# Reordered transposes, folds, weight splits and last-group work across the engines of a fused Fourier-mixer and MoE kernel

A Trainium2 kernel in raw Bass, reviewed for correctness before it was run.

## The reference

~~~python
import jax, jax.numpy as jnp
from jax import lax
import numpy as np
D_MODEL = 1024
BATCH = 1
SEQ = 4096
DEPTH = 1
N_MIXERS = 2
GRID_W = 64
N_FOURIER_GROUPS = 4
FOURIER_GROUP_DIM = D_MODEL // N_FOURIER_GROUPS
N_HEADS = 16
HEAD_DIM = D_MODEL // N_HEADS
WIN_ROWS = 8
WIN_COLS = 16
N_EXPERTS = 32
N_GROUPS = 4
EXPERTS_PER_GROUP = N_EXPERTS // N_GROUPS
TOP_K = 2
D_EXPERT = D_MODEL // 2
ROUTE_BLOCK = 256
DEEPNORM_ALPHA = (2 * DEPTH) ** 0.25
DEEPNORM_BETA = (8 * DEPTH) ** -0.25
LN_EPS = 1e-5
N_FOURIER_LAYERS = (DEPTH + N_MIXERS - 1) // N_MIXERS
N_NA_LAYERS = DEPTH // N_MIXERS
kernel_name = 'hybrid_fnet_natten_grouped_moe_deepnorm'
def layer_norm(x, g, b):
    xf = x.astype(jnp.float32)
    mu = xf.mean(-1, keepdims=True)
    var = jnp.square(xf - mu).mean(-1, keepdims=True)
    y = (xf - mu) * lax.rsqrt(var + LN_EPS) * g.astype(jnp.float32) + b.astype(jnp.float32)
    return y.astype(x.dtype)
def fourier_mixer(x, w_in, w_out):
    B, S, _ = x.shape
    u = (x @ w_in).reshape(B, S, N_FOURIER_GROUPS, FOURIER_GROUP_DIM)
    f = jnp.fft.fft2(u.astype(jnp.float32), axes=(1, 3), norm='ortho').real
    return f.reshape(B, S, D_MODEL).astype(x.dtype) @ w_out
def neighbourhood_attention_mixer(x, w_qkv, rpb, w_out):
    B, S, _ = x.shape
    rows = S // GRID_W
    kr = min(WIN_ROWS, rows)
    kc = min(WIN_COLS, GRID_W)
    qkv = (x @ w_qkv).reshape(B, S, 3, N_HEADS, HEAD_DIM)
    q = qkv[:, :, 0] * (HEAD_DIM ** -0.5)
    k = qkv[:, :, 1]
    v = qkv[:, :, 2]
    row_start = jnp.clip(jnp.arange(rows) - kr // 2, 0, rows - kr)
    cols = jnp.arange(GRID_W)
    col_start = jnp.clip(cols - kc // 2, 0, GRID_W - kc)
    col_mask = (cols[None, :] >= col_start[:, None]) & (cols[None, :] < col_start[:, None] + kc)
    mask = jnp.broadcast_to(col_mask[:, None, :], (GRID_W, kr, GRID_W)).reshape(GRID_W, kr * GRID_W)
    col_idx = jnp.clip(cols[None, :] - cols[:, None] + WIN_COLS - 1, 0, 2 * WIN_COLS - 2)
    def one_row(r):
        rs = row_start[r]
        q_r = lax.dynamic_slice_in_dim(q, r * GRID_W, GRID_W, axis=1)
        k_r = lax.dynamic_slice_in_dim(k, rs * GRID_W, kr * GRID_W, axis=1)
        v_r = lax.dynamic_slice_in_dim(v, rs * GRID_W, kr * GRID_W, axis=1)
        s = jnp.einsum('bqhd,bkhd->bhqk', q_r, k_r).astype(jnp.float32)
        row_idx = rs + jnp.arange(kr) - r + WIN_ROWS - 1
        bias = rpb[:, row_idx][:, :, col_idx]
        bias = bias.transpose(0, 2, 1, 3).reshape(N_HEADS, GRID_W, kr * GRID_W)
        s = jnp.where(mask, s + bias.astype(jnp.float32), -jnp.inf)
        p = jax.nn.softmax(s, axis=-1).astype(v.dtype)
        return jnp.einsum('bhqk,bkhd->bqhd', p, v_r)
    o = lax.map(one_row, jnp.arange(rows))
    o = o.transpose(1, 0, 2, 3, 4).reshape(B, S, D_MODEL)
    return o @ w_out
def grouped_moe(h, w_router, b_router, w_gate, w_up, w_down):
    B, S, D = h.shape
    T = B * S
    xt = h.reshape(T, D)
    scores = jax.nn.sigmoid((xt @ w_router).astype(jnp.float32))
    sel = (scores + b_router.astype(jnp.float32)).reshape(T, N_GROUPS, EXPERTS_PER_GROUP)
    group_score = lax.top_k(sel, TOP_K)[0].sum(-1)
    group = jnp.argmax(group_score, axis=-1)
    in_group = jnp.take_along_axis(sel, group[:, None, None], axis=1)[:, 0]
    _, local = lax.top_k(in_group, TOP_K)
    expert_idx = group[:, None] * EXPERTS_PER_GROUP + local
    gate = jnp.take_along_axis(scores, expert_idx, axis=1)
    gate = gate / gate.sum(-1, keepdims=True)
    A = T * TOP_K
    flat_e = expert_idx.reshape(A)
    order = jnp.argsort(flat_e, stable=True)
    sorted_e = flat_e[order]
    sorted_tok = order // TOP_K
    sorted_gate = gate.reshape(A)[order]
    counts = jnp.bincount(flat_e, length=N_EXPERTS)
    padded = (counts + ROUTE_BLOCK - 1) // ROUTE_BLOCK * ROUTE_BLOCK
    pad_end = jnp.cumsum(padded)
    pad_start = pad_end - padded
    seg_start = jnp.cumsum(counts) - counts
    dest = pad_start[sorted_e] + jnp.arange(A) - seg_start[sorted_e]
    n_blocks = -(-A // ROUTE_BLOCK) + N_EXPERTS
    P = n_blocks * ROUTE_BLOCK
    slot_tok = jnp.full((P,), T, jnp.int32).at[dest].set(sorted_tok.astype(jnp.int32))
    x_pad = jnp.concatenate([xt, jnp.zeros((1, D), xt.dtype)], axis=0)
    xs = x_pad[slot_tok].reshape(n_blocks, ROUTE_BLOCK, D)
    block_expert = jnp.minimum(
        jnp.searchsorted(pad_end, jnp.arange(n_blocks) * ROUTE_BLOCK, side='right'), N_EXPERTS - 1)
    def expert_block(args):
        xb, e = args
        hb = jax.nn.silu(xb @ w_gate[e]) * (xb @ w_up[e])
        return hb @ w_down[e]
    ys = lax.map(expert_block, (xs, block_expert)).reshape(P, D)
    contrib = ys[dest] * sorted_gate[:, None].astype(ys.dtype)
    out = jax.ops.segment_sum(contrib, sorted_tok, num_segments=T)
    return out.reshape(B, S, D)
def setup_inputs(seed: int = 0) -> dict:
    key = jax.random.key(seed)
    ks = jax.random.split(key, 14)
    f32 = jnp.float32
    def nrm(k, shape, scale):
        return jax.random.normal(k, shape, f32) * scale
    d_inv = D_MODEL ** -0.5
    return {
        'x': nrm(ks[0], (BATCH, SEQ, D_MODEL), 1.0),
        'fourier_w_in': nrm(ks[1], (N_FOURIER_LAYERS, D_MODEL, D_MODEL), d_inv),
        'fourier_w_out': nrm(ks[2], (N_FOURIER_LAYERS, D_MODEL, D_MODEL), d_inv * DEEPNORM_BETA),
        'na_w_qkv': nrm(ks[3], (N_NA_LAYERS, D_MODEL, 3 * D_MODEL), d_inv),
        'na_rpb': nrm(ks[4], (N_NA_LAYERS, N_HEADS, 2 * WIN_ROWS - 1, 2 * WIN_COLS - 1), 0.02),
        'na_w_out': nrm(ks[5], (N_NA_LAYERS, D_MODEL, D_MODEL), d_inv * DEEPNORM_BETA),
        'router_w': nrm(ks[6], (D_MODEL, N_EXPERTS), d_inv),
        'router_b': nrm(ks[7], (N_EXPERTS,), 0.01),
        'expert_w_gate': nrm(ks[8], (DEPTH, N_EXPERTS, D_MODEL, D_EXPERT), d_inv),
        'expert_w_up': nrm(ks[9], (DEPTH, N_EXPERTS, D_MODEL, D_EXPERT), d_inv),
        'expert_w_down': nrm(ks[10], (DEPTH, N_EXPERTS, D_EXPERT, D_MODEL), D_EXPERT ** -0.5 * DEEPNORM_BETA),
        'ln_g': 1.0 + nrm(ks[11], (DEPTH, 2, D_MODEL), 0.02),
        'ln_b': nrm(ks[12], (DEPTH, 2, D_MODEL), 0.02),
    }
def reference(x, fourier_w_in, fourier_w_out, na_w_qkv, na_rpb, na_w_out, router_w, router_b,
              expert_w_gate, expert_w_up, expert_w_down, ln_g, ln_b):
    for i in range(DEPTH):
        j = i // N_MIXERS
        if i % N_MIXERS == 0:
            y = fourier_mixer(x, fourier_w_in[j], fourier_w_out[j])
        else:
            y = neighbourhood_attention_mixer(x, na_w_qkv[j], na_rpb[j], na_w_out[j])
        x = layer_norm(DEEPNORM_ALPHA * x + y, ln_g[i, 0], ln_b[i, 0])
        y = grouped_moe(x, router_w, router_b, expert_w_gate[i], expert_w_up[i], expert_w_down[i])
        x = layer_norm(DEEPNORM_ALPHA * x + y, ln_g[i, 1], ln_b[i, 1])
    return x
_drawn_inputs = setup_inputs
def setup_inputs(seed=0):
    import zlib
    import numpy as np
    out = dict(_drawn_inputs(seed))
    spreads = {}
    factors = {}
    for name, (base, spread) in spreads.items():
        noise = np.random.default_rng([zlib.crc32(name.encode()), seed]).standard_normal(out[name].shape)
        drawn = base * np.exp(spread * noise) if base else spread * noise
        out[name] = __import__('jax').numpy.asarray(drawn.astype(out[name].dtype))
    for name, factor in factors.items():
        out[name] = (out[name] * factor).astype(out[name].dtype)
    return out
~~~

## The kernel before

This version passed the check below.

Parts that the change does not touch are left out, as marked.

~~~python
from contextlib import ExitStack
import numpy as np
import concourse.bass as bass
from concourse import mybir
P = 128
S, D = 4096, 1024
N2 = S // P
GROUP_DIM = 256
NG = D // GROUP_DIM
CH = D // P
HALF = 512
E, EG, EPG = 32, 4, 8
F = 512
FC = F // P
PAIRS = P // 2
GROUPS = PAIRS // 4
TILES = S // P
RANKS = S
BLOCKS = RANKS // P
LANE_BITS = P.bit_length() - 1
ENTRY_BITS = (E * BLOCKS).bit_length() - 1
MAX_TILES = 2 * TILES + 2 * E
SLOTS = 4
PIECES, GU_PIECES = 12, 8
FB = 8
LB = 4
ARENA = 16512
ALPHA = 2.0 ** 0.25
EPS = 1e-5
# ... lines 30 to 32 left out
ALU = mybir.AluOpType
ACT = mybir.ActivationFunctionType
AX = mybir.AxisListType.X
ds = bass.ds
def shape_constants():
# ... lines 38 to 75 left out
    first = np.tile(EPG - np.arange(EPG), EG)[None, :] * np.ones((P, 1))
# ... lines 77 to 93 left out
PASSES = ((0, 0), (0, 1), (1, 0))
# ... lines 95 to 105 left out
def jobs_odd(j):
    return (j + 1) // 2
def is_first(g, n=1):
    return isinstance(g, int) and g < n
def s2_base(g):
# ... lines 111 to 123 left out
def trunk_kernel(nc, x, w_in, w_out, router_w, router_b, w_gate, w_up, w_down, ln_g, ln_b,
                 consts, const_at, m2, row_of, out):
    yd = nc.dram_tensor("first_stage", [P, N2, D], F32).ap()
    hd = nc.dram_tensor("h_rows", [S + P, D], F32).ap()
    lists = nc.dram_tensor("expert_lists", [P * E * BLOCKS, 2], I32).ap()
    acc = nc.dram_tensor("sums", [S + P, D], F32).ap()
    with ExitStack() as ctx:
# ... lines 131 to 140 left out
        def sem(name):
            return ctx.enter_context(nc.semaphore(name))
        A = [at("a_hi", 0, CH * D, F32R), at("a_lo", 32, CH * D, F32R)]
        B = [at("b_hi", 64, CH * D, F32R), at("b_lo", 96, CH * D, F32R)]
        A, B = ([v.rearrange("p (c n) -> p c n", c=CH) for v in w] for w in (A, B))
# ... lines 146 to 228 left out
        T = T_t.rearrange("p (m g d) -> p m g d", m=2, g=NG)
# ... lines 230 to 237 left out
        pairs = [ctx.enter_context(nc.psum_tensor(f"ps{i}", [P, D], F32)) for i in range(4)]
# ... lines 239 to 284 left out
        JOB_TR = 18
        JOB_S1 = JOB_TR + 18
        JOB_END = JOB_S1 + 2 * N2
        STEPS = N2 // 4
        B_JOBS, AB_JOBS = 2 * CH, 4 * CH
# ... lines 290 to 324 left out
        EARLY, LATE = ((), (4, 5)), ((0, 1, 2, 3), (6, 7))
# ... lines 326 to 328 left out
        def expert_tiles(eng, tile):
            def expert(i, b, last=False):
                lo = eng.value_load(tstart[0:1, ds(2 * i + b, 1)], min_val=0, max_val=MAX_TILES)
                hi = eng.value_load(tstart[0:1, ds(2 * i + b + 1, 1)], min_val=2, max_val=MAX_TILES)
# ... lines 333 to 344 left out
        def _(sp):
# ... lines 346 to 349 left out
            for g in range(NG):
                sp.dma_start(w_out_s[:, 2 * g:2 * g + 2, :], w_out_v[:, 2 * g:2 * g + 2, :]
                             ).then_inc(wo_in[g], 16)
            sp.dma_start(w_in_s, w_in.rearrange("(c p) n -> p c n", p=P)).then_inc(wi_in, 16)
            x_v = x.rearrange("(p n) d -> p n d", n=N2)
            def load_x(i, b):
# ... lines 356 to 359 left out
            sp.dma_start(rowix[:, :], row_of).then_inc(ix_in, 16)
            sp.dma_start(rb[:, :], bcast(router_b, P)).then_inc(rb_in, 16)
            sp.wait_ge(pad_made, 1)
            sp.dma_start(lists.rearrange("(p e r) w -> p e (r w)", p=P, e=E),
# ... lines 364 to 396 left out
            load_m2(1, 1)
            sp.dma_start(rwv, router_w.rearrange("(c p) e -> p c e", p=P)).then_inc(rb_in, 16)
            for b in range(2):
                load_group(2 + b, b)
# ... lines 401 to 462 left out
        def _(pe):
# ... lines 464 to 491 left out
            for m in range(2):
                pe.wait_ge(folded_e if m == 0 else folded_o, 3 if m == 0 else 2)
                for g in range(NG):
                    for h in range(2):
# ... lines 496 to 508 left out
            def fold_product(k):
# ... lines 510 to 512 left out
                elif B_JOBS <= k < B_JOBS + 6:
                    n = JOB_END - 6 + k - B_JOBS
                    pe.wait_ge(job_act if n % 2 == 0 else job_dve,
                               jobs_even(n) if n % 2 == 0 else jobs_odd(n))
                elif k >= B_JOBS:
# ... lines 518 to 547 left out
            def second_stage(g, i, b):
                base_j = s2_base(g)
                pe.wait_ge(yt_in[b], 32 * i + 32)
                for jj in range(4):
                    if jj < 2 and not is_first(g, 3):
                        pe.wait_ge(xj_ev, base_j - 1 + jj)
                    elif jj == 3:
                        pe.wait_ge(xj_ev, base_j + 1)
                        pe.wait_ge(xl_ev, 4 * g + 1)
                    for c in range(2):
# ... lines 558 to 564 left out
            def product(g, m, ps, w, free, done, edge_row=False):
                if not is_first(g):
                    pe.wait_ge(free, g)
                for h in range(2):
                    cols = slice(h * HALF, (h + 1) * HALF)
                    if edge_row:
                        for n, (l, r) in enumerate(PASSES):
                            for c in range(CH):
                                nc.tensor.matmul(ps[:, cols], edge[l][:, c, :], A[r][:, c, cols],
                                                 start=(n == 0 and c == 0), stop=False)
                    for n, (l, r) in enumerate(PASSES):
                        for c in range(CH):
                            mm = nc.tensor.matmul(ps[:, cols], xt[l][:, m, c, :], w[r][:, c, cols],
                                                  start=(n == 0 and c == 0 and not edge_row),
                                                  stop=(n == 2 and c == CH - 1))
                mm.then_inc(done, 1)
            def turn_rows(g, b, base_j):
                last = isinstance(g, int) and g >= GROUPS - 2
                for s in range(2):
                    pe.wait_ge(h_ok, 2 * g + 1 + s)
                    for hh in range(2):
                        jj = 2 * s + hh
                        if jj < 3:
                            pe.wait_ge(xj_ev, base_j if last and jj == 0 else base_j - 2 + jj)
                            if not last:
                                pe.wait_ge(xl_ev, 4 * g + 10 + jj)
                        else:
                            pe.wait_ge(xj_ev, base_j + 1)
                        for c in range(4):
                            cc = 4 * hh + c
                            mm = nc.tensor.transpose(turn_bank(jj)[:, c * P:(c + 1) * P],
                                                     rows[:, b, s, cc * P:(cc + 1) * P], ident)
                        mm.then_inc(xj_ps, 1)
            def router(g, base_j):
                if not is_first(g):
                    pe.wait_ge(rk_ev, g)
                for c in range(CH):
                    if c % 4 == 0:
                        pe.wait_ge(xj_ev, base_j + 3 + c // 4)
                    mm = nc.tensor.matmul(psL, rwv[:, c, :], hT[:, c, :, :].rearrange("p s n -> p (s n)"),
                                          start=(c == 0), stop=(c == CH - 1))
                mm.then_inc(lg_ps, 1)
            def turn_scores(g):
                own_wait(pe, sg_ok, g + 1, pe_gate)
                for s in range(2):
                    mm = nc.tensor.transpose(psS[:, s * E:(s + 1) * E], scT[:, s * P:(s + 1) * P],
                                             ident[0:E, 0:E])
                mm.then_inc(st_ps, 1)
            def ranks(g):
                pe.wait_ge(m_ok, g + 1)
                r0, r1, r2 = (psR[:, i * E:(i + 1) * E] for i in range(3))
                nc.tensor.matmul(r0, before, msum[:, 0], start=True, stop=True)
                nc.tensor.matmul(r1, before, msum[:, 1], start=True, stop=False)
                nc.tensor.matmul(r1, ones, msum[:, 0], start=False, stop=True)
                nc.tensor.matmul(r2, ones, msum[:, 0], start=True, stop=False)
                nc.tensor.matmul(r2, ones, msum[:, 1], start=False, stop=True).then_inc(rk_ps, 1)
            def group(g, i, b):
                pe.wait_ge(xj_ev, s2_base(g) + 4)
                pe.wait_ge(xl_ev, 4 * g + 4)
                if is_first(g):
                    pe.wait_ge(edge_ok, 2)
                product(g, 1, psQ, B, q_ev, q_ps, edge_row=is_first(g))
                if not is_first(g, 2):
                    turn_scores(g - 2)
                product(g, 0, psP, A, p_ev, p_ps)
                if not (isinstance(g, int) and g == GROUPS - 1):
                    second_stage(g + 1, i if b == 0 else i + 1, 1 - b)
                if not is_first(g, 2):
                    ranks(g - 2)
                if not is_first(g):
                    turn_rows(g - 1, 1 - b, tr_base(g))
                    router(g - 1, tr_base(g))
            second_stage(0, 0, 0)
            pe.wait_ge(rb_in, 32)
            group(0, 0, 0)
            group(1, 0, 1)
            with pe.Fori(1, GROUPS // 2 - 1) as i:
                for b in range(2):
                    group(2 * i + b, i, b)
            for b in range(2):
                group(GROUPS - 2 + b, GROUPS // 2 - 1, b)
            turn_scores(GROUPS - 2)
            ranks(GROUPS - 2)
            turn_rows(GROUPS - 1, 1, tr_base(GROUPS))
            router(GROUPS - 1, tr_base(GROUPS))
            turn_scores(GROUPS - 1)
            ranks(GROUPS - 1)
            pe.sem_inc(x1_ps, 1)
            pe.sem_inc(y1_ps, 1)
            pe.wait_ge(p_ev, GROUPS)
            pe.wait_ge(q_ev, GROUPS)
            pe.wait_ge(xj_ev, tr_base(GROUPS) + 4)
            pe.wait_ge(tab_ok, 1)
            def turn_x(half, done):
                for c in range(4):
                    mm = nc.tensor.transpose(psX0[:, c * P:(c + 1) * P] if half == 0 else
                                             psX1[:, c * P:(c + 1) * P],
                                             xrow_s[:, 4 * half + c, :], ident)
# ... lines 663 to 668 left out
            def up_or_gate(ps, b, m, lo, hi):
                for n, (l, r) in enumerate(PASSES):
                    for c in range(CH):
                        mm = nc.tensor.matmul(ps, mxT[l][:, c, :],
                                              wgu[b][r][:, m, c, lo:hi],
                                              start=(n == 0 and c == 0), stop=(n == 2 and c == CH - 1))
                return mm
            def tile(t, e, b, lo, kind, last):
                pe.wait_ge(xh_ev, 2 * t + 2)
                pe.wait_ge(xlo_ev, 2 * t + 2)
                pe.wait_ge(wlo_ok, PIECES * e + 4)
                up_or_gate(psG, b, 0, 0, F).then_inc(g_ps, 1)
                pe.wait_ge(wlo_ok, PIECES * e + GU_PIECES)
                up_or_gate(psU[0], b, 1, 0, F // 2).then_inc(ua_ps, 1)
                up_or_gate(psU[1], b, 1, F // 2, F).then_inc(ub_ps, 1)
# ... lines 684 to 693 left out
                for h in range(2):
                    cols = slice(h * HALF, (h + 1) * HALF)
                    for n, (l, r) in enumerate(PASSES):
                        if h == 0 and n != 1:
                            pe.wait_ge(hh_ev if n == 0 else hl_ev, 2 * t + 2)
                        for c in range(FC):
                            mm = nc.tensor.matmul(psY[:, cols], hidT[l][:, c, :],
                                                  wd[r][:, c, cols],
                                                  start=(n == 0 and c == 0),
                                                  stop=(n == 2 and c == FC - 1))
                    mm.then_inc(y0_ps if h == 0 else y1_ps, 1)
            pe.wait_ge(xrow_in, 16)
            turn_x(0, x0_ps)
# ... lines 707 to 709 left out
        def _(act):
            def empty(dst, src, j):
                act.wait_ge(job_ps, j + 1)
                nc.scalar.copy(dst, src).then_inc(job_act, 1)
            def take_hi(k):
                act.wait_ge(ab_ps, k + 1)
                nc.scalar.copy(ab_dst(k, 0), bank[ab_bank(k)]).then_inc(ab_hi, 1)
            for j in range(0, JOB_S1, 2):
                dst = phase0_dst(j)
# ... lines 719 to 723 left out
                        empty(ych[:, b, n % 4 // 2, 0:HALF], bank[s1_bank(n)], JOB_S1 + n)
                    take_hi(2 * i + b)
            for k in range(B_JOBS, AB_JOBS):
                take_hi(k)
            def empty_s2(g):
                for jj in range(4):
                    act.wait_ge(xj_ps, s2_base(g) + jj + 1)
                    for m in range(2):
                        a = nc.scalar.copy(s2_dst(0, m, jj), s2_src(jj)[:, :, :, m, :])
                    a.then_inc(xj_ev, 1)
            def empty_turn(base_j, g):
                for jj in range(4):
                    act.wait_ge(xj_ps, base_j + jj + 1)
                    if jj == 0 and not is_first(g):
                        act.wait_ge(lg_ps, g)
                    hh = jj % 2
                    nc.scalar.copy(hT[:, 4 * hh:4 * hh + 4, jj // 2, :],
                                   turn_bank(jj).rearrange("p (c n) -> p c n", c=4)).then_inc(xj_ev, 1)
            def scores(g):
                act.wait_ge(lg_ps, g + 1)
                if not is_first(g):
                    act.wait_ge(st_ps, g)
                nc.scalar.activation(scT, psL, ACT.Sigmoid).then_inc(sg_ok, 1)
            def group(g, b, last=False):
                if not last:
                    empty_s2(g + 1)
                if not is_first(g):
                    empty_turn(tr_base(g), g - 1)
                    scores(g - 1)
                act.wait_ge(var_ok, g + 1)
                nc.scalar.activation(lnstd[:, 0:2], lnmv[:, 0:2, 1], ACT.Sqrt, bias=eps_c).then_inc(std_ok, 1)
                act.wait_ge(nrm_ok, g + 1)
# ... lines 756 to 759 left out
            empty_s2(0)
            act.wait_ge(xj_ev, 4)
            act.wait_ge(edge_zero, 2)
            nc.scalar.copy(edge[0][:, :, 0], xt[0][:, 1, :, 0].bitcast(F32)).then_inc(edge_read, 1)
            act.wait_ge(edge_read, 1)
            act.wait_ge(xl_ev, 4)
            nc.scalar.copy(xt[0][:, 1, :, 0], zer[:, 0:CH]).then_inc(edge_ok, 1)
            group(0, 0)
            group(1, 1)
# ... lines 769 to 771 left out
            group(GROUPS - 2, 0)
            group(GROUPS - 1, 1, last=True)
            act.wait_ge(p_ps, GROUPS)
            def split(e, j, dst):
                act.wait_ge(wraw_in[j % SLOTS], 16 * (PIECES // SLOTS * e + j // SLOTS + 1))
                nc.scalar.copy(dst, wraw[:, j % SLOTS, :]).then_inc(whi_ok, 1)
            def split_gu(e, b, js):
                for j in js:
                    split(e, j, gu_piece(b, 0, j))
            def turn_x(t):
                for half, ps, done in ((0, psX0, x0_ps), (1, psX1, x1_ps)):
                    act.wait_ge(done, t + 1 + half)
                    nc.scalar.copy(mxT[0][:, 4 * half:4 * half + 4, :].rearrange("p c n -> p (c n)"),
                                   ps).then_inc(xh_ev, 1)
            def tile(t, e, b, lo, kind, last):
                if kind == 0:
                    act.wait_ge(y1_ps, lo + 1)
# ... lines 789 to 798 left out
                turn_x(t + 1)
                if kind < 2 and not last:
                    split_gu(e + 1, 1 - b, LATE[kind])
                act.wait_ge(y0_ps, t + 1)
                entries_there(act, e, b, kind)
                act.wait_ge(y_out, 16 * t + 32)
                nc.scalar.mul(yrow[:, 0:HALF], psY[:, 0:HALF], gate_of(t, b, lo)).then_inc(ya_ok, 1)
            split_gu(0, 0, range(4))
            empty_turn(tr_base(GROUPS), GROUPS - 1)
            scores(GROUPS - 1)
            split_gu(0, 0, range(4, GU_PIECES))
            act.wait_ge(tab_ok, 1)
            turn_x(0)
# ... lines 812 to 821 left out
            def fin(t, b):
                deviation(t, b)
                if not is_first(t):
                    normalize(t - 1, (b - 1) % FB)
            for b in range(FB):
                fin(b, b)
            with act.Fori(1, TILES // FB) as i:
                for b in range(FB):
                    fin(FB * i + b, b)
            normalize(TILES - 1, FB - 1)
        @block.vector
        def _(dve):
            step = Steps(dve, dve_step)
            link = step.link
            nc.vector.memset(eps_c, EPS)
            nc.vector.memset(eps2_c, EPS / ALPHA ** 2)
            nc.vector.memset(base[:, :], 0.0)
            nc.vector.memset(zer, 0.0).then_inc(made, 1)
            dve.wait_ge(wi_in, 16)
            nc.vector.tensor_tensor(foldq[:, 0, :, 1:P], w_in_g[:, :, 1:P],
                                    w_in_g[:, :, GROUP_DIM - 1:P:-1], ALU.add).then_inc(folded_e, 1)
            nc.vector.tensor_copy(foldq[:, 0, :, 0:1], w_in_g[:, :, 0:1]).then_inc(folded_e, 1)
            nc.vector.tensor_copy(midv.rearrange("p c g -> p (c g)").rearrange("p (q o) -> p q o", o=1),
                                  w_in_g[:, :, P:P + 1]).then_inc(folded_e, 1)
            def empty(dst, src, j):
                dve.wait_ge(job_ps, j + 1)
                nc.vector.tensor_copy(dst, src).then_inc(job_dve, 1)
            for j in range(1, JOB_S1, 2):
                dst = phase0_dst(j)
                empty(dst, bank[j % 8][0:dst.shape[0], :], j)
            def take_lo(k):
                dve.wait_ge(ab_hi, k + 1)
                nc.vector.tensor_tensor(ab_dst(k, 1), bank[ab_bank(k)], ab_dst(k, 0).bitcast(F32),
                                        ALU.subtract).then_inc(ab_lo, 1)
            for i in range(STEPS):
                for b in range(2):
                    dve.wait_ge(y1_out[b], 16 * i + 16)
                    for n in range(8 * i + 4 * b + 1, 8 * i + 4 * b + 4, 2):
                        empty(ych[:, b, n % 4 // 2, HALF:D], bank[s1_bank(n)], JOB_S1 + n)
                    take_lo(2 * i + b)
            for b in range(2):
                dve.wait_ge(y1_out[b], 16 * STEPS + 16)
            for k in range(B_JOBS, AB_JOBS):
                take_lo(k)
# ... lines 866 to 868 left out
            def empty_s2(g):
                for jj in range(4):
                    dve.wait_ge(xj_ev, s2_base(g) + jj + 1)
                    for m in range(2):
                        a = nc.vector.tensor_tensor(s2_dst(1, m, jj), s2_src(jj)[:, :, :, m, :],
# ... lines 874 to 880 left out
            def rows_ready(g, b, i):
                dve.wait_ge(q_ps, g + 1)
                dve.wait_ge(rows_in[b], 32 * i + 32)
                nc.vector.scalar_tensor_tensor(rows[:, b, 0, :], rows[:, b, 0, :], ALPHA,
                                               psQ[:, :], ALU.mult, ALU.add)
                nc.vector.scalar_tensor_tensor(rows[:, b, 1, :], rows[:, b, 1, :], ALPHA,
                                               psQ[:, :], ALU.mult, ALU.subtract).then_inc(q_ev, 1)
                dve.wait_ge(p_ps, g + 1)
                dve.wait_ge(q_ev, g + 1)
                for s in range(2):
                    a = nc.vector.tensor_tensor(rows[:, b, s, :], rows[:, b, s, :], psP[:, :], ALU.add)
                a.then_inc(p_ev, 1)
                dve.wait_ge(p_ev, g + 1)
                for s in range(2):
                    a = statistics(rows[:, b, s, :], s)
                a.then_inc(var_ok, 1)
            def rows_finish(g, b):
                dve.wait_ge(std_ok, g + 1)
                link(nc.vector.reciprocal(lnrs[:, 0:2], lnstd[:, 0:2]))
# ... lines 900 to 909 left out
            def choose(g):
# ... lines 911 to 932 left out
                for k in range(2):
                    link(nc.vector.tensor_tensor(grp(onehot[k]), grp(onehot[k]), rep_last(geq, EPG),
                                                 ALU.mult))
                nc.vector.tensor_tensor(msum, onehot[0], onehot[1], ALU.add).then_inc(m_ok, 1)
            def take_ranks(g):
                dve.wait_ge(rk_ps, g + 1)
                link(nc.vector.tensor_tensor(
                    rank, psR[:, 0:2 * E].rearrange("p (s e) -> p s e", s=2),
                    rep_mid(base[:, :], 2), ALU.add))
                nc.vector.tensor_tensor(base[:, :], base[:, :], psR[:, 2 * E:3 * E],
                                        ALU.add).then_inc(rk_ev, 1)
                dve.wait_ge(rk_ev, g + 1)
                link(nc.vector.tensor_tensor(rank, rank, rep_mid(ebase, 2), ALU.add))
            def place(g):
                for k in range(2):
                    link(nc.vector.tensor_tensor(eq, sc, onehot[k], ALU.mult))
                    link(nc.vector.tensor_reduce(gk[:, :, k], eq, AX, ALU.add))
                link(nc.vector.tensor_tensor(gden, gk[:, :, 0], gk[:, :, 1], ALU.add))
                link(nc.vector.tensor_scalar(gden, gden, ALPHA, None, ALU.mult))
                link(nc.vector.reciprocal(gden, gden))
                if not is_first(g):
                    dve.wait_ge(list_out, 64 * g)
                nc.vector.tensor_tensor(paygv[:, :, :, 1].bitcast(F32), gk, rep_last(gden, 2),
                                        ALU.mult).then_inc(gate_ok, 1)
                for k in range(2):
                    link(nc.vector.tensor_tensor(eq, rank, onehot[k], ALU.mult))
                    link(nc.vector.tensor_reduce(
                        destf[:, :, k], eq, AX, ALU.add))
                link(nc.vector.tensor_copy(dint, destf.rearrange("p s k -> p (s k)")))
                link(nc.vector.tensor_scalar(dlane, dint, P - 1, ENTRY_BITS, ALU.bitwise_and,
                                             ALU.logical_shift_left))
                link(nc.vector.tensor_scalar(dint, dint, LANE_BITS, None, ALU.logical_shift_right))
                nc.vector.tensor_tensor(desti[:, :], dint, dlane, ALU.bitwise_or).then_inc(dest_ok, 1)
                dve.wait_ge(dest_ok, g + 1)
            ROWS_STEPS, ROUTE_STEPS = 3, 37
            def group(g, b, i):
                if not is_first(g, 2):
                    step.begin(2 * ROWS_STEPS + (ROUTE_STEPS + ROWS_STEPS) * (g - 2))
                    choose(g - 2)
                if not (isinstance(g, int) and g == GROUPS - 1):
                    empty_s2(g + 1)
                if not is_first(g, 2):
                    take_ranks(g - 2)
                rows_ready(g, b, i)
                if not is_first(g, 2):
                    place(g - 2)
                rows_finish(g, b)
                if not is_first(g, 2):
                    assert step.k == ROUTE_STEPS + ROWS_STEPS, step.k
            empty_s2(0)
            dve.wait_ge(edge_read, 1)
            dve.wait_ge(edge_zero, 2)
            dve.wait_ge(xl_ev, 4)
            nc.vector.tensor_copy(edge[1][:, :, 0], xt[1][:, 1, :, 0].bitcast(F32)).then_inc(edge_read, 1)
            dve.wait_ge(edge_read, 2)
            nc.vector.tensor_copy(xt[1][:, 1, :, 0], zer[:, 0:CH]).then_inc(edge_ok, 1)
            dve.wait_ge(rb_in, 32)
            dve.wait_ge(ln_in, 32)
            group(0, 0, 0)
            group(1, 1, 0)
            with dve.Fori(1, GROUPS // 2 - 1) as i:
                for b in range(2):
                    group(2 * i + b, b, i)
            for b in range(2):
                group(GROUPS - 2 + b, b, GROUPS // 2 - 1)
            def split(e, j, hi, lo):
                dve.wait_ge(whi_ok, PIECES * e + j + 1)
                nc.vector.tensor_tensor(lo, wraw[:, j % SLOTS, :], hi.bitcast(F32),
                                        ALU.subtract).then_inc(wlo_ok, 1)
            def split_gu(e, b, js):
                for j in js:
                    split(e, j, gu_piece(b, 0, j), gu_piece(b, 1, j))
            for n, g in enumerate((GROUPS - 2, GROUPS - 1)):
                choose(g)
                split_gu(0, 0, (0, 1) if n == 0 else (4, 5))
                take_ranks(g)
                place(g)
                if n == 0:
                    split_gu(0, 0, (2, 3))
            link(nc.vector.tensor_tensor(
                cmp, rep_last(base[0:1, :], S // P), rep_mid(steps[0:1, :], E), ALU.is_gt))
            link(nc.vector.tensor_reduce(ntile[0:1, :], cmp, AX, ALU.add))
            link(nc.vector.tensor_scalar_max(ntile[0:1, :], ntile[0:1, :], 2.0))
            nc.vector.memset(cum[0:1, 0:1], 0.0)
            link(nc.vector.tensor_tensor_scan(cum[0:1, 1:E + 1], ntile[0:1, :], zer[0:1, 0:E], 0.0,
                                              ALU.add, ALU.add))
            nc.vector.tensor_copy(tstart[0:1, :], cum[0:1, :]).then_inc(tab_ok, 1)
            dve.wait_ge(tab_ok, 1)
            def turn_x(t):
                for half, ps in ((0, psX0), (1, psX1)):
                    hi, lo = (mxT[n][:, 4 * half:4 * half + 4, :].rearrange("p c n -> p (c n)")
                              for n in range(2))
                    dve.wait_ge(xh_ev, 2 * t + half + 1)
                    nc.vector.tensor_tensor(lo, ps, hi.bitcast(F32), ALU.subtract).then_inc(xlo_ev, 1)
            def tile(t, e, b, lo_t, kind, last):
                if kind == 0:
                    for c in range(FC):
                        split(e, GU_PIECES + c, wd[0][:, c, :], wd[1][:, c, :])
                if kind < 2 and not last:
                    split_gu(e + 1, 1 - b, EARLY[kind])
                for half, done, ok in ((0, ua_ps, hida_ok), (1, ub_ps, hidb_ok)):
                    cols = slice(half * F // 2, (half + 1) * F // 2)
# ... lines 1035 to 1038 left out
                                            ALU.mult).then_inc(ok, 1)
                for half in range(2):
                    hi, lo = (hidT[n][:, 2 * half:2 * half + 2, :].rearrange("p c n -> p (c n)")
                              for n in range(2))
                    dve.wait_ge(hh_ev, 2 * t + half + 1)
                    nc.vector.tensor_tensor(lo, psH[half],
                                            hi.bitcast(F32), ALU.subtract).then_inc(hl_ev, 1)
                turn_x(t + 1)
                if kind < 2 and not last:
                    split_gu(e + 1, 1 - b, LATE[kind])
                dve.wait_ge(y1_ps, t + 2)
                entries_there(dve, e, b, kind)
                dve.wait_ge(y_out, 16 * t + 32)
                nc.vector.tensor_scalar(yrow[:, HALF:D], psY[:, HALF:D], gate_of(t, b, lo_t), None,
                                        ALU.mult).then_inc(yd_ok, 1)
            split_gu(0, 0, (6, 7))
            turn_x(0)
            expert_tiles(dve, tile)
            dve.wait_ge(ln2_in, 32)
            def invert(t, b):
                b %= LB
                dve.wait_ge(fstd_ok, t + 1)
                link(nc.vector.reciprocal(lnrs[:, b:b + 1], lnstd[:, b:b + 1]))
                nc.vector.scalar_tensor_tensor(lnsh[:, b:b + 1], lnmv[:, b, 0:1], -1.0,
                                               lnrs[:, b:b + 1], ALU.mult, ALU.mult).then_inc(fnn_ok, 1)
            def normal(t, i, b):
                dve.wait_ge(fin_in[b], 16 * i + 16)
                statistics(fin_r[:, b, :], b % LB).then_inc(fn_ok, 1)
            def gain(t, b):
                dve.wait_ge(fg_ok, t + 1)
                nc.vector.tensor_tensor(fin_r[:, b, :], fin_r[:, b, :], lng2,
                                        ALU.mult).then_inc(fb_ok, 1)
            def fin(t, i, b):
                step.begin(start + 2 * t if is_first(t) else start + 2 * t - 1)
                normal(t, i, b)
                if not is_first(t):
                    invert(t - 1, (b - 1) % FB)
                if not is_first(t, 2):
                    gain(t - 2, (b - 2) % FB)
            start = step.start + step.k
# ... lines 1079 to 1088 left out
        def _(pool):
            nc.gpsimd.iota(padl.rearrange("p (r w) -> p r w", w=2), [[0, BLOCKS], [0, 2]], base=S,
                           channel_multiplier=1).then_inc(pad_made, 1)
            pool.wait_ge(wi_in, 16)
            nc.gpsimd.memset(foldq[:, 1, :, 0:1], 0.0).then_inc(folded_o, 1)
            nc.gpsimd.tensor_tensor(foldq[:, 1, :, 1:P], w_in_g[:, :, 1:P],
                                    w_in_g[:, :, GROUP_DIM - 1:P:-1], ALU.subtract).then_inc(folded_o, 1)
            def fetch(g, i, b):
                if not is_first(g, 2):
                    pool.wait_ge(xj_ps, tr_base(g - 1) + 4)
                    pool.wait_ge(h_out[b], 64 * i)
# ... lines 1100 to 1107 left out
            def list_tokens(g):
                if not is_first(g):
                    pool.wait_ge(list_out, 64 * g)
                nc.gpsimd.tensor_copy(paygv[:, :, :, 0], rep_last(rowix[:, ds(2 * g, 2)], 2)
                                      ).then_inc(payg_ok, 1)
                pool.wait_ge(payg_ok, g + 1)
                pool.wait_ge(gate_ok, g + 1)
                own_wait(pool, dest_ok, g + 1, pool_gate)
                for s in range(2):
                    for k in range(2):
                        pool.indirect_dma_start(
                            lists, bass.IndirectOffsetOnAxis(ap=desti[:, 2 * s + k:2 * s + k + 1], axis=0),
                            payg[:, 4 * s + 2 * k:4 * s + 2 * k + 2], None).then_inc(list_out, 16)
            def shift(g, b):
                for s in range(2):
                    pool.wait_ge(hg_ok, 2 * g + s + 1)
                    nc.gpsimd.tensor_tensor(rows[:, b, s, :], rows[:, b, s, :], lnb[:, :],
                                            ALU.add).then_inc(h_ok, 1)
                own_wait(pool, h_ok, 2 * g + 2, pool_gate)
                for s in range(2):
                    for dst in (hd, acc):
                        pool.indirect_dma_start(
                            dst, bass.IndirectOffsetOnAxis(ap=rowg[:, 2 * b + s:2 * b + s + 1], axis=0),
                            rows[:, b, s, :], None).then_inc(h_out[b], 16)
            def group(g, b, i):
                if not (is_first(g) or isinstance(g, int) and g == GROUPS - 1):
                    fetch(g + 1, i if b == 0 else i + 1, 1 - b)
                if not is_first(g, 2):
                    list_tokens(g - 2)
                shift(g, b)
            pool.wait_ge(ix_in, 16)
            pool.wait_ge(ab_ps, AB_JOBS)
            pool.wait_ge(ln_in, 32)
            pool.wait_ge(pad_out, 48)
            fetch(0, 0, 0)
            fetch(1, 0, 1)
            group(0, 0, 0)
            group(1, 1, 0)
            with pool.Fori(1, GROUPS // 2 - 1) as i:
                for b in range(2):
                    group(2 * i + b, b, i)
            for b in range(2):
                group(GROUPS - 2 + b, b, GROUPS // 2 - 1)
            list_tokens(GROUPS - 2)
            list_tokens(GROUPS - 1)
# ... lines 1153 to 1166 left out
            def scatter(t):
# ... lines 1168 to 1170 left out
                pool.indirect_dma_start(acc, bass.IndirectOffsetOnAxis(ap=sx[:, 0:1], axis=0),
                                        yrow, None, compute_op=ALU.add).then_inc(y_out, 16)
                own_wait(pool, y_out, 16 * t + 16, pool_gate)
                nc.gpsimd.tensor_copy(sx[:, :], sxn[:, :]).then_inc(sx_ok, 1)
                own_wait(pool, sx_ok, 2 * t + 3, pool_gate)
            def tile(t, e, b, lo, kind, last):
                entries_there(pool, e, b, kind)
                own_wait(pool, x1_ps, t + 1, pool_gate)
# ... lines 1179 to 1191 left out
            pool.indirect_dma_start(acc, bass.IndirectOffsetOnAxis(ap=sx[:, 0:1], axis=0),
                                    yrow, None, compute_op=ALU.add).then_inc(y_out, 16)
            pool.wait_ge(ln2_in, 32)
            def fin(t, b):
                pool.wait_ge(fb_ok, t + 1)
                nc.gpsimd.tensor_tensor(fin_r[:, b, :], fin_r[:, b, :], lnb2,
                                        ALU.add).then_inc(fh_ok, 1)
            with pool.Fori(0, TILES // FB) as i:
                for b in range(FB):
                    fin(FB * i + b, b)
_INS = ["x", "fourier_w_in", "fourier_w_out", "router_w", "router_b",
        "expert_w_gate", "expert_w_up", "expert_w_down", "ln_g", "ln_b"]
def kernel(**inputs):
# ... lines 1205 to 1208 left out
    def declare(name, a):
        arrays[name] = a
        ap[name] = nc.dram_tensor(name, a.shape, mybir.dt.from_np(a.dtype), kind="ExternalInput").ap()
# ... lines 1212 to 1217 left out
    out = nc.dram_tensor("out", (1, S, D), F32, kind="ExternalOutput").ap()
# ... lines 1219 to 1225 left out
~~~

## The change

The change shortens waits at the phase boundaries without altering the arithmetic. Rows of `h` are now transposed column half by column half, so the router product can start on the first four chunks after two evacuations instead of three, and the wait for the router weights moves to the first router call. The vector engine folds `w_in` part-way through the phase-0 evacuations instead of ahead of them. In the last group and the tail, layer-norm completion and the shift run before routing bookkeeping, and most of expert 0's weight splits run after the tile table is published.

~~~diff
--- before.py
+++ after.py
@@ -579,12 +579,13 @@
                                                   stop=(n == 2 and c == CH - 1))
                 mm.then_inc(done, 1)
             def turn_rows(g, b, base_j):
                 last = isinstance(g, int) and g >= GROUPS - 2
-                for s in range(2):
-                    pe.wait_ge(h_ok, 2 * g + 1 + s)
-                    for hh in range(2):
-                        jj = 2 * s + hh
+                for hh in range(2):
+                    for s in range(2):
+                        jj = 2 * hh + s
+                        if hh == 0:
+                            pe.wait_ge(h_ok, 2 * g + 1 + s)
                         if jj < 3:
                             pe.wait_ge(xj_ev, base_j if last and jj == 0 else base_j - 2 + jj)
                             if not last:
                                 pe.wait_ge(xl_ev, 4 * g + 10 + jj)
@@ -595,13 +596,15 @@
                             mm = nc.tensor.transpose(turn_bank(jj)[:, c * P:(c + 1) * P],
                                                      rows[:, b, s, cc * P:(cc + 1) * P], ident)
                         mm.then_inc(xj_ps, 1)
             def router(g, base_j):
-                if not is_first(g):
+                if is_first(g):
+                    pe.wait_ge(rb_in, 32)
+                else:
                     pe.wait_ge(rk_ev, g)
                 for c in range(CH):
                     if c % 4 == 0:
-                        pe.wait_ge(xj_ev, base_j + 3 + c // 4)
+                        pe.wait_ge(xj_ev, base_j + 2 + c // 2)
                     mm = nc.tensor.matmul(psL, rwv[:, c, :], hT[:, c, :, :].rearrange("p s n -> p (s n)"),
                                           start=(c == 0), stop=(c == CH - 1))
                 mm.then_inc(lg_ps, 1)
             def turn_scores(g):
@@ -634,9 +637,8 @@
                 if not is_first(g):
                     turn_rows(g - 1, 1 - b, tr_base(g))
                     router(g - 1, tr_base(g))
             second_stage(0, 0, 0)
-            pe.wait_ge(rb_in, 32)
             group(0, 0, 0)
             group(1, 0, 1)
             with pe.Fori(1, GROUPS // 2 - 1) as i:
                 for b in range(2):
@@ -735,10 +737,10 @@
                 for jj in range(4):
                     act.wait_ge(xj_ps, base_j + jj + 1)
                     if jj == 0 and not is_first(g):
                         act.wait_ge(lg_ps, g)
-                    hh = jj % 2
-                    nc.scalar.copy(hT[:, 4 * hh:4 * hh + 4, jj // 2, :],
+                    hh = jj // 2
+                    nc.scalar.copy(hT[:, 4 * hh:4 * hh + 4, jj % 2, :],
                                    turn_bank(jj).rearrange("p (c n) -> p c n", c=4)).then_inc(xj_ev, 1)
             def scores(g):
                 act.wait_ge(lg_ps, g + 1)
                 if not is_first(g):
@@ -836,18 +838,21 @@
             nc.vector.memset(eps_c, EPS)
             nc.vector.memset(eps2_c, EPS / ALPHA ** 2)
             nc.vector.memset(base[:, :], 0.0)
             nc.vector.memset(zer, 0.0).then_inc(made, 1)
-            dve.wait_ge(wi_in, 16)
-            nc.vector.tensor_tensor(foldq[:, 0, :, 1:P], w_in_g[:, :, 1:P],
-                                    w_in_g[:, :, GROUP_DIM - 1:P:-1], ALU.add).then_inc(folded_e, 1)
-            nc.vector.tensor_copy(foldq[:, 0, :, 0:1], w_in_g[:, :, 0:1]).then_inc(folded_e, 1)
-            nc.vector.tensor_copy(midv.rearrange("p c g -> p (c g)").rearrange("p (q o) -> p q o", o=1),
-                                  w_in_g[:, :, P:P + 1]).then_inc(folded_e, 1)
+            def fold_even():
+                dve.wait_ge(wi_in, 16)
+                nc.vector.tensor_tensor(foldq[:, 0, :, 1:P], w_in_g[:, :, 1:P],
+                                        w_in_g[:, :, GROUP_DIM - 1:P:-1], ALU.add).then_inc(folded_e, 1)
+                nc.vector.tensor_copy(foldq[:, 0, :, 0:1], w_in_g[:, :, 0:1]).then_inc(folded_e, 1)
+                nc.vector.tensor_copy(midv.rearrange("p c g -> p (c g)").rearrange("p (q o) -> p q o", o=1),
+                                      w_in_g[:, :, P:P + 1]).then_inc(folded_e, 1)
             def empty(dst, src, j):
                 dve.wait_ge(job_ps, j + 1)
                 nc.vector.tensor_copy(dst, src).then_inc(job_dve, 1)
             for j in range(1, JOB_S1, 2):
+                if j == 11:
+                    fold_even()
                 dst = phase0_dst(j)
                 empty(dst, bank[j % 8][0:dst.shape[0], :], j)
             def take_lo(k):
                 dve.wait_ge(ab_hi, k + 1)
@@ -973,11 +978,15 @@
                     empty_s2(g + 1)
                 if not is_first(g, 2):
                     take_ranks(g - 2)
                 rows_ready(g, b, i)
+                last = isinstance(g, int) and g == GROUPS - 1
+                if last:
+                    rows_finish(g, b)
                 if not is_first(g, 2):
                     place(g - 2)
-                rows_finish(g, b)
+                if not last:
+                    rows_finish(g, b)
                 if not is_first(g, 2):
                     assert step.k == ROUTE_STEPS + ROWS_STEPS, step.k
             empty_s2(0)
             dve.wait_ge(edge_read, 1)
@@ -1001,15 +1010,14 @@
                                         ALU.subtract).then_inc(wlo_ok, 1)
             def split_gu(e, b, js):
                 for j in js:
                     split(e, j, gu_piece(b, 0, j), gu_piece(b, 1, j))
-            for n, g in enumerate((GROUPS - 2, GROUPS - 1)):
+            for g in (GROUPS - 2, GROUPS - 1):
                 choose(g)
-                split_gu(0, 0, (0, 1) if n == 0 else (4, 5))
+                if g == GROUPS - 1:
+                    split_gu(0, 0, (0, 1))
                 take_ranks(g)
                 place(g)
-                if n == 0:
-                    split_gu(0, 0, (2, 3))
             link(nc.vector.tensor_tensor(
                 cmp, rep_last(base[0:1, :], S // P), rep_mid(steps[0:1, :], E), ALU.is_gt))
             link(nc.vector.tensor_reduce(ntile[0:1, :], cmp, AX, ALU.add))
             link(nc.vector.tensor_scalar_max(ntile[0:1, :], ntile[0:1, :], 2.0))
@@ -1050,9 +1058,9 @@
                 entries_there(dve, e, b, kind)
                 dve.wait_ge(y_out, 16 * t + 32)
                 nc.vector.tensor_scalar(yrow[:, HALF:D], psY[:, HALF:D], gate_of(t, b, lo_t), None,
                                         ALU.mult).then_inc(yd_ok, 1)
-            split_gu(0, 0, (6, 7))
+            split_gu(0, 0, range(2, GU_PIECES))
             turn_x(0)
             expert_tiles(dve, tile)
             dve.wait_ge(ln2_in, 32)
             def invert(t, b):
@@ -1122,20 +1130,26 @@
                 for s in range(2):
                     pool.wait_ge(hg_ok, 2 * g + s + 1)
                     nc.gpsimd.tensor_tensor(rows[:, b, s, :], rows[:, b, s, :], lnb[:, :],
                                             ALU.add).then_inc(h_ok, 1)
+            def store_h(g, b):
                 own_wait(pool, h_ok, 2 * g + 2, pool_gate)
                 for s in range(2):
                     for dst in (hd, acc):
                         pool.indirect_dma_start(
                             dst, bass.IndirectOffsetOnAxis(ap=rowg[:, 2 * b + s:2 * b + s + 1], axis=0),
                             rows[:, b, s, :], None).then_inc(h_out[b], 16)
             def group(g, b, i):
-                if not (is_first(g) or isinstance(g, int) and g == GROUPS - 1):
+                last = isinstance(g, int) and g == GROUPS - 1
+                if not (is_first(g) or last):
                     fetch(g + 1, i if b == 0 else i + 1, 1 - b)
+                if last:
+                    shift(g, b)
                 if not is_first(g, 2):
                     list_tokens(g - 2)
-                shift(g, b)
+                if not last:
+                    shift(g, b)
+                store_h(g, b)
             pool.wait_ge(ix_in, 16)
             pool.wait_ge(ab_ps, AB_JOBS)
             pool.wait_ge(ln_in, 32)
             pool.wait_ge(pad_out, 48)
~~~

## The check

The check is the build for the chip, then a run in the instruction-level simulator with its race detector on. The run must end, and the outputs must be finite and agree with the reference within bounds. The ways it can end:

A. it passes
B. a data race: two accesses to the same memory (SBUF, PSUM or DRAM) that nothing orders, a PSUM bank conflict among them
C. a semaphore race: a wait that different increments can meet, or an increment or clear that is not ordered with a wait and can change what the wait sees
D. deadlock or hang: instructions wait on each other for ever, whether the build finds the cycle, the simulator stops, or the run times out
E. NaN or inf turns up in an output or on the way
F. wrong values: finite, but they differ from the reference by more than the check allows
G. a read of memory that was never written or still holds another tile's data, or an access out of bounds
H. the build refuses the kernel: no space, an operand or instruction that the hardware rules do not allow, or a check of the builder such as low-precision accumulation
I. the chip stops the program with an error

## The review, before the run

**Transposes, `hT`, router.** PE now has `jj = 2 * hh + s`. ACT has `hh = jj // 2` and `jj % 2` as the row set, so the two agree. Chunks 0..3 of `hT` need `jj` 0 and 1, and chunks 4..7 need 2 and 3. The wait `base_j + 2 + c // 2` gives `base_j+2` at c=0 and `base_j+4` at c=4, which is exact. ACT may write chunks 4..7 while PE reads 0..3; those bytes are disjoint. Overwriting `hT` is still held by `act.wait_ge(lg_ps, g)`.

`h_ok` is waited at 2g+1 and then 2g+2 in the `hh == 0` pass. The `hh == 1` pass needs no more.

**Transpose banks.** The waits imply three rotating banks. Second-stage jj 0..3 use X0, X1, X2, X0, and turn jj 0..3 use X1, X2, X0, X1. Bank use follows `jj`, which still runs 0..3, so `base_j - 2 + jj`, `base_j + 1` and `xl_ev 4*g+10+jj` keep their meaning. `xj_ps` and `xj_ev` still rise by four per turn, so `fetch` and `s2_base` still agree.

**`psL`.** This place deserves the least trust, because its placement is not shown. The router may now write `psL` while ACT reads turn bank 2 (X0); before, only bank 3 (X1) could overlap. The PSUM page of the Trainium skill makes that a collision if bank and quadrant are shared. `psP` and `psQ` take four banks and the rotation three, leaving one. `psL` (256 columns), `psS` (64) and `psR` (96) total 416 of 512 columns. The router's `pe.wait_ge(rk_ev, g)` suggests that `psL` shares that last bank with `psR`. Probably safe.

**`rb_in`.** Only the router reads `rwv`, and `router(0)` now waits for 32. Group 0 has its own waits: `yt_in`, `xj_ev`, `xl_ev`, `edge_ok`. SP issues the `rwv` load before `load_group(2, 0)`, so there is no cycle.

**Fold at j == 11.** The index is odd, so the loop reaches it. The job constants place the transposes of folded `w_in` at jobs 18..35, and PE waits `folded_e` 3 there. Jobs 0..17 need evacuations only through job 9 (17 − 8), all before the fold. The `w_in` load shows no wait on DVE. No deadlock. Had those transposes come first, this would hang, but `JOB_TR = 18` says otherwise.

**Last group (15).** DVE runs `rows_finish(15)` before `place(13)`. `rows_finish` needs `std_ok` 16. ACT gets there after `scores(14)`, which needs `router(14)`, which needs `rk_ev` 14. `take_ranks(13)` has already given that. `place(13)` is needed only by `list_tokens(13)`, which Pool runs after `shift(15)`; `shift(15)` needs only `hg_ok`. No cycle. Linked steps still total 40, so the assertion holds and the tail continues from the same count.

**Pool.** `store_h` keeps its `h_ok` 2g+2 wait before the DMAs. The two gated waits stay in the order `dest_ok`, `h_ok`. `h_out` and `list_out` counts are unchanged.

**Splits.** DVE still splits pieces 0..7 in order: 0 and 1 after `choose(15)`, then 2..7 after `tab_ok`. `wlo_ok` still reaches 8 before expert 0's last pieces. ACT splits 0..3 before `scores(15)`, so `choose(15)` is not blocked. Pieces 4 and 5 reuse slots freed by DVE splits 0 and 1; pieces 6 and 7 wait for splits 2 and 3, whose high parts ACT has already made. PE's `turn_x(0)` waits for `tab_ok` and `xrow_in`, besides `p_ev`, `q_ev` and `xj_ev`. Each moved split runs later than before, so none can overwrite a live buffer earlier.

**Numerics and reads.** Router accumulation order is unchanged, and no operand's shape or dtype changes. Every moved read keeps its producer wait.

Chances: A 0.82, B 0.06, C 0.02, D 0.04, E 0.01, F 0.02, G 0.02, H 0.01, I 0.00.

Forecast: A.

## The result

The version passed the check.

## Which parts matter

Each of these was run through the same check:

- the change without its part at lines 583 to 599 (from `for s in range(2):`) of the kernel before: gave wrong values ("output 0 (1, 4096, 1024): relative error 2.567e-01 (under 2e-2 is asked for); farthest at (0, 2499, 566): 1.295589566230774 for -0.29487520456314087")
- the change without its part at lines 603 to 638 (from `pe.wait_ge(xj_ev, base_j + 3 + c // 4)`) of the kernel before: passed the check

## Why

**Transposes and `hT`.** Three places must agree: the PE order, the ACT placement and the router's wait.

PE now issues `jj = 2 * hh + s`, so `jj` 0 and 1 carry column half 0 of row sets 0 and 1, and `jj` 2 and 3 carry half 1. ACT decodes the same way: `hh = jj // 2`, and `jj % 2` picks the row set.

The run without the part at lines 583 to 599 shows what one side alone does. PE then issues `jj = 2 * s + hh` while ACT keeps the new decoding. `jj` 0 and 3 still land correctly. `jj` 1 carries set 0, half 1, but ACT files it as set 1, half 0; `jj` 2 is the mirror case. `hT` is fully written and its counts still fit, so nothing hangs or reads unwritten bytes. The router logits are wrong, and the run reported relative error 2.567e-01.

That part ends at the line `if not is_first(g):`, so the run also lacked the new `pe.wait_ge(rb_in, 32)`, while the old one stayed deleted. The load was ordered all the same. DVE passes `dve.wait_ge(rb_in, 32)` before `group(0, 0, 0)`, and its `rows_ready` there raises `q_ev`. In `group(1, 0, 1)` PE waits for `q_ev` at 1 in `product` before it reaches `router(0)`. So the swapped blocks explain the wrong values, and a late load of `rwv` does not.

**The router's wait.** `base_j + 2 + c // 2` is `base_j + 2` at c = 0 and `base_j + 4` at c = 4. Chunks 0 to 3 need evacuations 0 and 1; chunks 4 to 7 need 2 and 3. The run without the part at lines 603 to 638 kept `base_j + 3 + c // 4`, which asks for one more at c = 0 and the same at c = 4, and it passed; it also kept the old `pe.wait_ge(rb_in, 32)`. Both waits gave values that pass, so for the values the looser wait is a matter of time. A wait of `base_j + 1` at c = 0 would let the matmul read row set 1 before ACT copies it (not run). Reuse of `hT` is held by `act.wait_ge(lg_ps, g)`.

**The fold.** `j == 11` is met by the odd loop. Before the fold DVE waits for jobs up to 9, so it hangs if PE's `folded_e` wait comes before job 9. The pass shows that it does not. An even number in the test would skip the fold and leave PE waiting on `folded_e` for ever (not run).

**Last group, g = 15.** DVE runs `rows_finish(15)` before `place(13)`. `rows_finish(15)` waits for `std_ok` from ACT, and `take_ranks(13)` has already raised `rk_ev` to 14, which PE needs for `router(14)`. Pool's `shift(15)` waits for `hg_ok` and not for `place(13)`. `store_h` keeps its gate on `h_ok` at 2g + 2, so the stores still follow the addition. The linked steps still add up to 40, as the assertion asks.

**Weight splits.** DVE now makes splits 0 and 1 after `choose(15)` and 2 to 7 after `tab_ok`. ACT runs `scores(15)` between its pieces 0 to 3 and 4 to 7. That order now carries more weight. With pieces 4 to 7 ahead of `scores(15)`, ACT would wait for a refilled slot. If SP refills it after DVE's split 0, that split sits behind `choose(15)`, which needs `scores(15)`: a cycle (not run; the refill code is left out).

**Not settled.** The other moves were not run apart. The places of `psL`, `psR` and `turn_bank` in PSUM, and the memory that `w_in_s` shares, are in lines left out. Only runs that hold all of these moves at once speak for them.

## On a chip

The router may now write `psL` while ACT still reads turn bank 2, and the Trainium skill's PSUM page says that two engines on one bank and quadrant at once raise an error and can corrupt data on a chip. The simulator run passed with its race detector on, but no chip run is shown and the bank of `psL` is not printed. This rests on that skill page and on the code.

## The review in hindsight

The forecast was right. The step that decided it was the comparison of both sides: "PE now has `jj = 2 * hh + s`. ACT has `hh = jj // 2` and `jj % 2` as the row set, so the two agree." The run with the PE side left out failed with wrong values, so this was the pair that had to match. The count "`base_j+2` at c=0 and `base_j+4` at c=4, which is exact" also holds; the run with the older, stricter wait passed too.

There is one small gap. On `rb_in` the review relied on the new wait in `router(0)`. It did not notice that DVE's own `rb_in` wait, followed by `q_ev`, already orders the load before PE's `router(0)`. The conclusion does not change. Its doubt about `psL` was reasonable, and the printed code does not close it.

## What to carry to other kernels

When a producer's loop order changes, decode the shared index on the consumer's side and compare every value, since counts can stay right while the blocks land in swapped places. Then derive each partial wait from the new order: list which evacuations each chunk needs and compare with the wait at that chunk. When a wait moves or goes, look for another chain of semaphores that already orders the same access.
